# A change to a kernel

A Trainium2 kernel in Tile. Each change is traced through the code before it is run; then its result is given, and at the end why.

## The inputs

From the reference program:

~~~python
D_MODEL = 1024
BATCH = 1
SEQ = 1024
DEPTH = 1
MEM_LEN = 256
RMS_EPS = 1e-6
SB_HEADS = 16
SB_HEAD_DIM = 64
SB_WIDTH = SB_HEADS * SB_HEAD_DIM
SB_BLOCK = 128
SSM_EXPAND = 2
SSM_INNER = SSM_EXPAND * D_MODEL
SSM_HEAD_DIM = 64
SSM_HEADS = SSM_INNER // SSM_HEAD_DIM
SSM_GROUPS = 4
SSM_STATE = 128
SSM_CONV = 4
SSM_CHUNK = 128
SSM_CONV_DIM = SSM_INNER + 2 * SSM_GROUPS * SSM_STATE
XA_HEADS = 4
XA_HEAD_DIM = D_MODEL // XA_HEADS
FFN_HIDDEN = ((8 * D_MODEL + 767) // 768) * 256
IN_SIZES = (SB_WIDTH, SB_WIDTH, SB_WIDTH, SSM_INNER, SSM_CONV_DIM, SSM_HEADS, D_MODEL, D_MODEL)
IN_WIDTH = 3 * SB_WIDTH + SSM_INNER + SSM_CONV_DIM + SSM_HEADS + 2 * D_MODEL
kernel_name = "hybrid_stickbreak_ssd_gated_block"
_drawn_inputs = setup_inputs
def setup_inputs(seed: int = 0) -> dict:
    key = jax.random.key(seed)
    ks = jax.random.split(key, 32)
    f32 = jnp.float32
    def dense(k, shape, fan_in):
        return jax.random.normal(k, shape, f32) * (fan_in ** -0.5)
    def gain(k, shape):
        return 1.0 + 0.02 * jax.random.normal(k, shape, f32)
    dt0 = jnp.exp(jax.random.uniform(ks[5], (DEPTH, SSM_HEADS), f32,
                                     minval=math.log(1e-3), maxval=math.log(1e-1)))
    dt_bias = dt0 + jnp.log(-jnp.expm1(-dt0))
    a_log = jnp.log(jax.random.uniform(ks[6], (DEPTH, SSM_HEADS), f32, minval=1.0, maxval=16.0))
    return {
        "x": jax.random.normal(ks[0], (BATCH, SEQ, D_MODEL), f32),
        "mem": jax.random.normal(ks[1], (BATCH, MEM_LEN, D_MODEL), f32),
        "g_pre_mix": gain(ks[2], (DEPTH, D_MODEL)),
        "w_in": dense(ks[3], (DEPTH, D_MODEL, IN_WIDTH), D_MODEL),
        "conv_w": dense(ks[4], (DEPTH, SSM_CONV, SSM_CONV_DIM), SSM_CONV),
        "conv_b": 0.01 * jax.random.normal(ks[7], (DEPTH, SSM_CONV_DIM), f32),
        "dt_bias": dt_bias,
        "a_log": a_log,
        "d_skip": 1.0 + 0.1 * jax.random.normal(ks[8], (DEPTH, SSM_HEADS), f32),
        "g_ssm_norm": gain(ks[9], (DEPTH, SSM_INNER)),
        "w_br_att": dense(ks[10], (DEPTH, SB_WIDTH, D_MODEL), SB_WIDTH),
        "w_br_ssm": dense(ks[11], (DEPTH, SSM_INNER, D_MODEL), SSM_INNER),
        "w_mix_out": dense(ks[12], (DEPTH, D_MODEL, D_MODEL), D_MODEL),
        "g_post_mix": gain(ks[13], (DEPTH, D_MODEL)),
        "g_pre_xa": gain(ks[14], (DEPTH, D_MODEL)),
        "g_mem": gain(ks[15], (DEPTH, D_MODEL)),
        "w_xq": dense(ks[16], (DEPTH, D_MODEL, D_MODEL), D_MODEL),
        "w_xkv": dense(ks[17], (DEPTH, D_MODEL, 2 * D_MODEL), D_MODEL),
        "w_xo": dense(ks[18], (DEPTH, D_MODEL, D_MODEL), D_MODEL),
        "g_post_xa": gain(ks[19], (DEPTH, D_MODEL)),
        "g_pre_ffn": gain(ks[20], (DEPTH, D_MODEL)),
        "w_gu": dense(ks[21], (DEPTH, D_MODEL, 2 * FFN_HIDDEN), D_MODEL),
        "w_down": dense(ks[22], (DEPTH, FFN_HIDDEN, D_MODEL), FFN_HIDDEN),
        "g_post_ffn": gain(ks[23], (DEPTH, D_MODEL)),
    }
def setup_inputs(seed=0):
    import zlib
    import numpy as np
    out = dict(_drawn_inputs(seed))
    spreads = {}
    factors = {'conv_b': 6.044,
     'g_ssm_norm': 4.316,
     'g_post_mix': 3.446,
     'g_pre_xa': 4.465,
     'g_mem': 3.002,
     'g_post_xa': 12.957,
     'g_pre_ffn': 11.753,
     'g_post_ffn': 23.603}
    for name, (base, spread) in spreads.items():
        noise = np.random.default_rng([zlib.crc32(name.encode()), seed]).standard_normal(out[name].shape)
        drawn = base * np.exp(spread * noise) if base else spread * noise
        out[name] = __import__('jax').numpy.asarray(drawn.astype(out[name].dtype))
    for name, factor in factors.items():
        out[name] = (out[name] * factor).astype(out[name].dtype)
    return out
~~~

## The kernel

This version passes the check below. Parts that the changes do not touch are left out, as marked.

~~~python
from contextlib import ExitStack
import concourse.bass as bass
import concourse.tile as tile
from concourse import mybir
from concourse.masks import make_identity
from concourse._compat import with_exitstack
F32 = mybir.dt.float32
F32R = mybir.dt.float32r
BF16 = mybir.dt.bfloat16
AF = mybir.ActivationFunctionType
ALU = mybir.AluOpType
PSUM = bass.MemoryType.PSUM
DRAM = bass.MemoryType.DRAM
P = 128
S = 1024
D = 1024
KT = D // P
NCH = S // P
HALF = 512
EPS = 1e-6
C_Q, C_K, C_V, C_Z = 0, 1024, 2048, 3072
C_X, C_DT, C_GA = 5120, 8192, 8224
NH, HD = 16, 64
NG, GH = 4, 8
FFN = 2816
NF = FFN // P
ML = 256
FILL_LEFT, FILL_RIGHT = 96, 224
@with_exitstack
def hybrid_block(ctx, tc, a, out, dbg=None):
    nc = tc.nc
    V, A, G, T = nc.vector, nc.scalar, nc.gpsimd, nc.tensor
    def pool(stack, name, bufs=1, space=None, side=None):
        kw = {} if space is None else {"space": space}
        if side is not None:
            kw["side"] = side
        if space is not DRAM:
            kw["reuse_waits"] = "tile"
        return stack.enter_context(tc.tile_pool(name=name, bufs=bufs, **kw))
    uid = [0]
    def mk(pl, shape, dt, tag, bufs=None):
        uid[0] += 1
        kw = {} if bufs is None else {"bufs": bufs}
        return pl.tile(shape, dt, tag=tag, name=f"{tag}_{uid[0]}", **kw)
    dram = pool(ctx, "scratch", 1, DRAM)
    def scr(name, shape, dt=F32):
        return dram.tile(shape, dt, tag=name, name=name)
# ... lines 48 to 69 left out
    def hi_sb(o, i, eng=None):
        if eng is None:
            turn[0] += 1
            eng = "pa"[turn[0] % 2]
        if eng == "p":
            G.tensor_scalar(o, i, 1.0, 0.0, ALU.mult, ALU.add)
        elif eng == "v":
            V.tensor_copy(o, i)
        else:
            A.activation(o, i, AF.Copy)
    def lo_of(o, i, hi, eng=V):
        eng.tensor_tensor(o, i, hi.bitcast(F32), ALU.subtract)
    def mm3(ps, sh, sl, mh, ml, start, stop):
        first = T.matmul(ps, sh, mh, start=start, stop=False)
        T.matmul(ps, sh, ml, start=False, stop=False)
        T.matmul(ps, sl, mh, start=False, stop=stop)
        return first
    def load_split(wp, src, shape, rb=3, eng=None):
        raw = mk(wp, shape, F32, "wraw", bufs=rb)
        nc.sync.dma_start(raw, src)
        hi = mk(wp, shape, F32R, "whi")
        lo = mk(wp, shape, F32R, "wlo")
        hi_sb(hi, raw, eng)
        lo_of(lo, raw, hi)
        return hi, lo
    def colblock(w, c0, n=P):
        return w[:, c0:c0 + n].rearrange("(k p) f -> p k f", p=P)
    cp = pool(ctx, "const")
    ident = mk(cp, [P, P], F32, "ident")
# ... lines 99 to 101 left out
    def pcol(nm, k):
        c = P + rows[nm] + k
        return prmT[:, c:c + 1]
    def cw(t, f):
        return prmT[:, t * 24 + f:t * 24 + f + 1]
# ... lines 107 to 114 left out
    def filler(name, bytes_, side=None):
        mk(pool(ctx, name, side=side), [P, bytes_ // 4], F32, name)
    filler("fill_l", FILL_LEFT)
    filler("fill_r", FILL_RIGHT, "right")
    def rstd_of(ms):
        r = mk(stats, [P, 1], F32, "rstd")
        G.tensor_scalar(r, ms, EPS, None, ALU.add)
        G.tensor_tensor(r, r, mhalf, ALU.pow)
        return r
    def pre_norm(psp, xt, yt, gbc, outs):
        ms = mk(stats, [P, 1], F32, "ms")
        A.activation(yt, xt, AF.Square, scale=D ** -0.5, accum_out=ms)
        V.scalar_tensor_tensor(yt, xt, rstd_of(ms), gbc, ALU.mult, ALU.mult)
        for kh, (hi, lo) in enumerate(outs):
            pt = mk(psp, [P, 4, P], F32, "tr")
            for k in range(4):
                T.transpose(pt[:, k, :], yt[:, (kh * 4 + k) * P:(kh * 4 + k + 1) * P], ident)
            A.activation(hi, pt, AF.Copy)
            V.tensor_tensor(lo, pt, hi.bitcast(F32), ALU.subtract)
    def load_gain(pl, nm):
        t = mk(pl, [P, D], F32, nm)
        nc.sync.dma_start(t, a[nm][0].partition_broadcast(P))
        return t
    def winograd_weights(rawp, sfp, swp, loads, pool_ops=0):
        r0 = mk(rawp, [P, 4, 2, P], F32, "wr")
        r1 = mk(rawp, [P, 4, 2, P], F32, "wr")
        for r, kh in ((r0, 0), (r1, 1)):
            for dst, s in loads(r, kh):
                nc.sync.dma_start(dst, s)
        a11, a21, a12, a22 = r0[:, :, 0], r0[:, :, 1], r1[:, :, 0], r1[:, :, 1]
        s1, s2, s3, s4 = [mk(sfp, [P, 4, P], F32, "sf") for _ in range(4)]
        G.tensor_tensor(s1, a21, a22, ALU.add)
        G.tensor_tensor(s2, s1, a11, ALU.subtract)
        G.tensor_tensor(s3, a11, a21, ALU.subtract)
        G.tensor_tensor(s4, a12, s2, ALU.subtract)
        ws = []
        both = {}
        for i in ((6, 0, 1, 2, 3, 4, 5) if pool_ops else range(7)):
            both[i] = mk(swp, [P, 2, 4, P], F32R, "sw")
        for i, t in enumerate((a11, s1, s2, a12, s3, s4, a22)):
            w = both[i][:, 0], both[i][:, 1]
            on_pool = i < pool_ops
            hi_sb(w[0], t, "p" if on_pool else "a")
            lo_of(w[1], t, w[0], G if on_pool else V)
            ws.append(w)
        return ws
    def issue_behind(ins, mark):
        tc.add_manual_dep(ins.ins, mark.ins.name,
                          mybir.DependencyInfo(mybir.DependencyClass.NoSync, mybir.DependencyReason.DATA), reason="order")
    def behind(marks):
        st = ExitStack()
        for m in marks:
            st.enter_context(tc.issue_after(m.ins))
        return st
    def acc3(ps, w, b, first, last, tiles=None):
        for k in range(4):
            bh, bl = (b[0][:, k, :], b[1][:, k, :]) if tiles is None else tiles[k]
            T.matmul(ps, w[0][:, k, :], bh, start=first and k == 0, stop=False, skip_group_check=True)
            T.matmul(ps, w[0][:, k, :], bl, start=False, stop=False, skip_group_check=True)
            ins = T.matmul(ps, w[1][:, k, :], bh, start=False, stop=last and k == 3, skip_group_check=True)
        return ins
    ends = []
    def winograd_pair(psp, ws, hb, y, between=None):
        wa11, ws1, ws2, wa12, ws3, ws4, wa22 = ws
        pa_, pc_ = mk(psp, [P, HALF], F32, "mm"), mk(psp, [P, HALF], F32, "mm")
        acc3(pa_, wa11, hb["b11"], True, False)
        if between is not None:
            acc3(pc_, ws1, hb["t1"], True, False)
            pb_ = mk(psp, [P, HALF], F32, "mm")
            y = between(acc3(pb_, wa12, hb["b21"], True, True))
        A.activation(y[0][0], pa_, AF.Copy)
        if between is None:
            acc3(pc_, ws1, hb["t1"], True, False)
        A.activation(y[1][1], pc_, AF.Copy)
        acc3(pa_, ws2, hb["t2"], False, False)
        A.activation(y[0][1], pa_, AF.Copy)
        if between is None:
            pb_ = mk(psp, [P, HALF], F32, "mm")
            acc3(pb_, wa12, hb["b21"], True, True)
        V.tensor_tensor(y[0][0], y[0][0], pb_, ALU.add)
        acc3(pa_, ws3, hb["t3"], False, False)
        V.tensor_tensor(y[1][1], y[1][1], pa_, ALU.add)
        acc3(pc_, ws4, hb["b22"], False, True)
        V.tensor_tensor(y[0][1], y[0][1], pc_, ALU.add)
        ends.append(acc3(pa_, wa22, hb["t4"], False, True))
        return pa_
    HB = ("b11", "b21", "b22", "t1")
    HT = ("t2", "t3", "t4")
    LATE_GATES = 4
    with ExitStack() as pa:
        hp_ = pool(pa, "hT")
        hb = {n: tuple(mk(hp_, [P, 4, HALF], F32R, n + s) for s in "hl") for n in HB}
        pa2 = ExitStack()
        hp2_ = pool(pa2, "hT2")
        hb.update({n: tuple(mk(hp2_, [P, 4, HALF], F32R, n + s) for s in "hl") for n in HT[:1]})
        pz = ExitStack()
        rp = pool(pz, "zraw", 10, side="right")
        loads = []
        def block(r0, c0):
            ts = []
            for j in range(2):
                t = mk(rp, [P, 2, HALF], F32, "zr")
                loads.append(nc.sync.dma_start(t, w_in[r0 + j * 256:r0 + (j + 1) * 256, c0:c0 + HALF].rearrange("(k p) f -> p k f", p=P)))
                ts.append(t)
            return ts
        def blocks(c0):
            return block(0, c0), block(0, c0 + HALF), block(512, c0 + HALF), block(512, c0)
        with ExitStack() as p1:
            vh = pool(p1, "vsplit", 8)
            bt = pool(p1, "b12t", 3)
            dp = pool(p1, "dtu", 3)
            mp = pool(p1, "memp")
            gp = pool(p1, "gain")
            jp = pool(p1, "sqs", 2)
            t4 = pool(p1, "t4x0", 4)
            tt = pool(p1, "tcomb", 6)
            psp = pool(p1, "ps1", 2, PSUM)
            xts = {}
            def load_x(c):
                xts[c] = mk(t4, [P, D], F32, "x4") if c % 4 >= 2 else mk(rp, [P, 2, HALF], F32, "zr").rearrange("p a t -> p (a t)")
                return nc.sync.dma_start(xts[c], x_in[c * P:(c + 1) * P, :])
            load_x(0)
# ... lines 237 to 247 left out
            def columns():
                with behind([x_last]):
                    nc.sync.dma_start(dsk, a["d_skip"][0].partition_broadcast(P))
                    prm = [mk(mp, [P, P], F32, f"prm{i}") for i in range(2)]
# ... lines 252 to 256 left out
                pt = mk(psp, [P, 4, P], F32, "tr", bufs=5)
                for i, t in enumerate(prm):
                    T.transpose(pt[:, i, :], t, ident)
                A.activation(prmT, pt[:, 0:2].rearrange("p i f -> p (i f)"), AF.Copy)
# ... lines 261 to 263 left out
            def normed(c, eng):
                xt = xts[c]
                junk = mk(jp, [P, D], BF16, "junk")
                ms = mk(stats, [P, 1], F32, "ms")
                A.activation(junk, xt, AF.Square, scale=D ** -0.5, accum_out=ms)
                eng.scalar_tensor_tensor(xt, xt, rstd_of(ms), gx, ALU.mult, ALU.mult)
                return xt
            def turned(yt, kh):
                pt = mk(psp, [P, 4, P], F32, "tr", bufs=5)
                for k in range(4):
                    T.transpose(pt[:, k, :], yt[:, (kh * 4 + k) * P:(kh * 4 + k + 1) * P], ident)
                return pt
# ... lines 276 to 279 left out
                def put(nm, t, eng=V):
                    hi, lo = (x[:, :, cs] for x in hb[nm])
                    A.activation(hi, t, AF.Copy)
                    eng.tensor_tensor(lo, t, hi.bitcast(F32), ALU.subtract)
# ... lines 284 to 307 left out
            def put_v(pl, tag, c, i, x):
                vt = mk(pl, [P, HALF], F32, tag)
                A.activation(vt, x, AF.Copy)
                nc.sync.dma_start(v_d[1 + c * P:1 + (c + 1) * P, i * HALF:(i + 1) * HALF], vt)
            def first_products(c):
                cs = slice(c * P, (c + 1) * P)
                ps = mk(psp, [P, HALF], F32, "pv")
                for n, nm in enumerate(("b11", "b21")):
                    acc3(ps, [t[:, :, cs] for t in hb[nm]], None, n == 0, n == 1, wv[4 * n:4 * n + 4])
                    if n == 0:
                        A.activation(uv[c], ps, AF.Copy)
                put_v(bt, "b12", c, 0, ps)
            for c in range(4):
                chunk_pair(c)
                if c == 0:
                    columns()
                else:
                    first_products(c - 1)
                if c == 1:
                    with behind([x_last]):
                        a21, a22 = block(0, C_V + HALF), block(512, C_V + HALF)
            first_products(3)
            def dt_add(pt, terms, start):
                for n, (k0, nm) in enumerate(terms):
                    for k in range(4):
                        for j in range(2):
                            T.matmul(pt[0:64], wds[:, k0 + k, :], hb[nm][j][:, k, :], start=start and n == k == j == 0,
                                     stop=n == len(terms) - 1 and k == 3 and j == 1, skip_group_check=True)
            d11, d0, d1 = [mk(dp, [64, HALF], F32, "du") for _ in range(3)]
            pt = mk(psp, [P, HALF], F32, "pdt", bufs=1)
# ... lines 338 to 343 left out
            V.tensor_tensor(d1, d11, pt[0:64], ALU.add)
            for i, t in enumerate((d0, d1)):
                nc.sync.dma_start(dt_d[:, :, i * HALF:(i + 1) * HALF].rearrange("j h t -> (j h) t"), t)
            a11, a12 = block(0, C_V), block(512, C_V)
        hp3_ = pool(pa2, "hT3")
        hb.update({n: tuple(mk(hp3_, [P, 4, HALF], F32R, n + s) for s in "hl") for n in HT[1:]})
        with ExitStack() as p1:
# ... lines 351 to 360 left out
            def put_z(c, i, x):
                if c % 2 == 0:
                    two["t"] = mk(op, [P, S], F32, "zo")
                sg = two["t"][:, c % 2 * HALF:(c % 2 + 1) * HALF]
                A.activation(sg, x, AF.Sigmoid)
                V.tensor_tensor(sg, x, sg, ALU.mult)
                nc.sync.dma_start(zs_d[c * P:(c + 1) * P, i * HALF:(i + 1) * HALF], sg)
            def both(fn):
                for q in range(2):
                    fn(q)
            def product(ps, ts, nm, first, last, by_chunk=False):
                bh, bl = hb[nm]
                ws = []
# ... lines 374 to 380 left out
                for k, c in kc:
# ... lines 382 to 384 left out
                    T.matmul(ps[c], bh[:, k, cs], wl, start=False, stop=False, skip_group_check=True)
                    T.matmul(ps[c], bl[:, k, cs], wh, start=False, stop=last and k == 3, skip_group_check=True)
            def rest_of_v():
                def bank(x):
                    return [mk(psp, [P, HALF], F32, x) for _ in range(4)]
# ... lines 390 to 425 left out
            def dt_chain(load):
                aneg = mk(cp, [P, 1], F32, "aneg")
                with behind([x_last]):
                    for q in range(4):
                        nc.sync.dma_start(aneg[q * 32:(q + 1) * 32], a["a_log"][0].unsqueeze(1))
                A.activation(aneg, aneg, AF.Exp)
                QT = S // 4
# ... lines 433 to 435 left out
                for q in range(4):
                    for t, src in zip((u, e), (dt_d[0], dt_d[1])):
                        with behind([load]):
                            nc.sync.dma_start(t[q * 32:(q + 1) * 32], src[:, q * QT:(q + 1) * QT])
                    with behind([x_last]):
                        nc.sync.dma_start(dtb[q * 32:(q + 1) * 32], a["dt_bias"][0].unsqueeze(1))
                V.scalar_tensor_tensor(u, u, dtb, e, ALU.add, ALU.add)
# ... lines 443 to 465 left out
                for (src, dst), (hi, lo) in zip(((acs, sum_d), (key, key_d)), ((u, e), (q_, rc))):
                    hi, lo = hi.bitcast(F32R), lo.bitcast(F32R)
                    V.tensor_copy(hi, src)
                    lo_of(lo, src, hi)
                    for j, t in enumerate((hi, lo)):
                        for q in range(4):
                            nc.sync.dma_start(dst[j, :, q * QT:(q + 1) * QT], t[q * 32:(q + 1) * 32].bitcast(F32))
                nc.sync.dma_start(dts_d, dts)
            def store_v(c, i, x):
                nc.sync.dma_start(v_d[1 + c * P:1 + (c + 1) * P, i * HALF:(i + 1) * HALF], x)
            def token_major(j, c0, put, i0):
                a11, a21, a22, a12 = blocks(c0)
                if j == 1:
                    dt_chain(loads[-1])
                banks = ["ma", "mb"][::1 if j % 2 == 0 else -1]
                def bank(x):
                    return [mk(psp, [P, HALF], F32, banks[x]) for _ in range(4)]
# ... lines 483 to 485 left out
                E_ = G
# ... lines 487 to 531 left out
        acm = mk(dtp, [P, NCH, 32], F32, "acm")
        eam = mk(dtp, [P, NCH, 32], F32, "eam")
        wm = mk(dtp, [P, NCH, 32], F32, "wm")
        cdm = mk(dtp, [P, NCH, 32], F32, "cdm")
        with ExitStack() as p1:
            rp = pool(p1, "xraw", 3, side="right")
            sfp = pool(p1, "xsf", 4, side="right")
            swp = pool(p1, "xsw", 9, side="right")
            t4 = pool(p1, "t4b", 6)
            t2 = pool(p1, "t2c", 2)
            dts = mk(pool(p1, "dts"), [P, 2, S // 4], F32, "dts")
            psp = pool(p1, "psx0", 6, PSUM)
            ps1 = pool(p1, "ps1b", 2, PSUM)
            def adjacent(c0):
                def loads(r, kh):
                    yield r.rearrange("p k b f -> p k (b f)"), w_in[kh * 512:(kh + 1) * 512, c0:c0 + 2 * P].rearrange("(k p) f -> p k f", p=P)
                return loads
            pend, ripe = [], []
            def tail(f, acc):
                dst = xs_d[f // 4][:, (f % 4) * P:(f % 4 + 1) * P] if f < 16 else bt_d[f - 16]
                for half in range(2):
                    pt = mk(ps1, [P, HALF], F32, "tr")
                    for c in range(4):
                        cc = half * 4 + c
                        T.transpose(pt[:, c * P:(c + 1) * P], acc[:, cc * P:(cc + 1) * P], ident)
                    st = mk(t2, [P, HALF], F32, "b2")
                    A.activation(st, pt, AF.Copy)
                    nc.sync.dma_start(dst[half * HALF:(half + 1) * HALF].rearrange("(c p) f -> p c f", p=P),
                                      st.rearrange("p (c f) -> p c f", f=P))
            def conv(f, y):
                acc = mk(t4, [P, S], F32, "b4")
                A.activation(acc, y, AF.Identity, scale=cw(3, f), bias=pcol("conv_b", f))
                for sh in (1, 2, 3):
                    V.scalar_tensor_tensor(acc[:, sh:], y[:, :S - sh], cw(3 - sh, f), acc[:, sh:], ALU.mult, ALU.add)
                A.activation(y, acc, AF.Sigmoid)
                G.tensor_tensor(acc, acc, y, ALU.mult)
                if 16 <= f < 20:
                    nc.sync.dma_start(bf_d[f - 16], acc)
                if f >= 20:
                    nc.sync.dma_start(cf_d[f - 20], acc)
                else:
                    pend.append((f, acc))
            def gate(f, y):
                A.activation(y, y, AF.Sigmoid)
                nc.sync.dma_start(g_d[f * P:(f + 1) * P, :], y)
            def pair(c0, f, fin, npool):
                ws = winograd_weights(rp, sfp, swp, adjacent(c0), npool)
                y, ys = [], []
                def turns(third):
                    for t in ripe:
                        with behind([third]):
                            tail(*t)
                    ripe[:] = pend
                    pend.clear()
                    y.extend(mk(t4, [P, S], F32, "b4") for _ in range(2))
                    ys.extend([t[:, 0:HALF], t[:, HALF:S]] for t in y)
                    return ys
                p = winograd_pair(psp, ws, hb, None, turns)
                if f == gts[-1][1]:
                    for i, t in enumerate(ripe):
                        with behind(ends[-1:] if i == len(ripe) - 1 else []):
                            tail(*t)
                A.activation(ys[1][0], p, AF.Copy)
                fin(f, y[0])
                fin(f + 1, y[1])
            jobs = [(C_X + f * P, f, conv) for f in list(range(16, 24, 2)) + list(range(0, 16, 2))]
            gts = [(C_GA + f * P, f, gate) for f in range(0, 16 - LATE_GATES, 2)]
            order = [(-(-(i + 0.5) / len(l)), n, j) for n, l in enumerate((jobs, gts)) for i, j in enumerate(l)]
            order = [t[2] for t in sorted(order, key=lambda t: t[:2])]
            order.remove(gts[-1])
            order.append(gts[-1])
            def dt_columns():
                nc.sync.dma_start(dts, dts_d)
                for i, dst in enumerate((dtm, acm)):
                    src = dts[:, i]
                    ps = mk(ps1, [P, HALF], F32, "tr")
                    for j in range(2):
                        T.transpose(ps[:, j * P:(j + 1) * P], src[:, j * P:(j + 1) * P], ident)
                        V.tensor_copy(dst.rearrange("p (q j) h -> p j q h", j=2)[:, j],
                                      ps[:, j * P:(j + 1) * P].rearrange("p (q h) -> p q h", h=32))
                nc.sync.dma_start(end_d, acm[P - 1:P])
                nc.sync.dma_start(cdm, end_d[0].partition_broadcast(P))
                A.activation(eam, acm, AF.Exp)
                V.tensor_tensor(wm, cdm, acm, ALU.subtract)
                A.activation(wm, wm, AF.Exp)
                V.tensor_tensor(wm, wm, dtm, ALU.mult)
                A.activation(cdm, cdm, AF.Exp)
            for i, j in enumerate(order):
                if i == 2:
                    dt_columns()
                pair(*j, 3 if i == 0 else 0)
            b12 = tuple(mk(hp_, [P, 4, HALF], F32R, "t1" + s) for s in "hl")
            for i in range(2):
                raw = mk(rp, [P, 2, HALF], F32, "wr")
                nc.sync.dma_start(raw, hb_d[:, 2 * i:2 * i + 2])
                hi_sb(b12[0][:, 2 * i:2 * i + 2], raw, "a")
                lo_of(b12[1][:, 2 * i:2 * i + 2], raw, b12[0][:, 2 * i:2 * i + 2])
            quarters = [[hb["b11"], b12], [hb["b21"], hb["b22"]]]
            def hT(k, half):
                return tuple(t[:, k % 4, :] for t in quarters[k // 4][half])
        pa2.close()
        with ExitStack() as p2:
            wp = pool(p2, "w2", 2, side="right")
            vp = pool(p2, "vp", 2, side="right")
            t2 = pool(p2, "t2b", 2, side="right")
            cb_ = pool(p2, "cst2", 1, side="right")
            bp = pool(p2, "beta", 4, side="right")
            wt = pool(p2, "wt", 4, side="right")
            qk = pool(p2, "qk", 4, side="right")
            psm = pool(p2, "psm", 2, PSUM)
            psc = pool(p2, "psc", 3, PSUM)
            pst = pool(p2, "pst", 2, PSUM)
            psv = pool(p2, "psv", 1, PSUM)
            mask = mk(cb_, [P, S], BF16, "mask")
            V.memset(mask, 0.0)
            G.affine_select(mask[:, S - P:], mask[:, S - P:], [[-1, P]], ALU.is_gt, 1.0, base=0, channel_multiplier=1)
            marks, sig = [], []
            PIN = 8
            FQ = 1
            def dense(c0, evac):
                st = {}
                def first():
                    st["w"] = load_split(wp, colblock(w_in, c0), [P, KT, P], 1)
                def part(half, kk):
                    def run():
                        if kk == 0:
                            st["ps"] = mk(psm, [P, HALF], F32, "mm")
                        whi, wlo = st["w"]
                        for k in range(kk * FQ, kk * FQ + FQ):
                            ins = mm3(st["ps"], whi[:, k, :], wlo[:, k, :], *hT(k, half), k == 0, k == KT - 1)
                            if k == kk * FQ and len(marks) >= PIN:
                                issue_behind(ins, marks[-PIN])
                        if kk == KT // FQ - 1:
                            evac(st["ps"], half)
                    return run
                return [first] + [part(half, kk) for half in range(2) for kk in range(KT // FQ)]
            heads = {}
            def qk_proj(hp):
                for j in range(2):
                    heads[2 * hp + j] = {}
                def rooms(half, *names):
                    if half == 0:
                        for n in names:
                            for j in range(2):
                                heads[2 * hp + j][n] = mk(qk, [P, S], F32R, n)
                    sl = slice(half * HALF, (half + 1) * HALF)
                    return [heads[2 * hp + j][n][:, sl] for n in names for j in range(2)]
                def move(dst, src):
                    nc.sync.dma_start(dst.bitcast(F32), src.bitcast(F32))
                def ev_q(ps, half):
                    q0, q1 = rooms(half, "qs")
                    low = mk(t2, [P, HALF], F32R, "gt")
                    A.activation(q0, ps, AF.Copy)
                    A.activation(q1[HD:P], ps[HD:P], AF.Copy)
                    V.tensor_tensor(low, ps, q0.bitcast(F32), ALU.subtract)
                    move(q0[HD:P], low[0:HD])
                    move(q1[0:HD], low[HD:P])
                def ev_k(ps, half):
                    h0, h1, l0, l1 = rooms(half, "kh", "kl")
                    low = mk(t2, [P, HALF], F32R, "gt")
                    A.activation(h0, ps, AF.Copy)
                    A.activation(h1[HD:P], ps[HD:P], AF.Copy)
                    V.tensor_tensor(low, ps, h0.bitcast(F32), ALU.subtract)
                    move(h0[HD:P], h0[0:HD])
                    move(h1[0:HD], h1[HD:P])
                    for j, l in enumerate((l0, l1)):
                        for r in (l[0:HD], l[HD:P]):
                            move(r, low[j * HD:(j + 1) * HD])
                return dense(C_Q + hp * P, ev_q), dense(C_K + hp * P, ev_k)
            def gate_proj(gi):
                def ev(ps, half):
                    gt = mk(t2, [P, HALF], F32, "gt")
                    A.activation(gt, ps, AF.Sigmoid)
                    nc.sync.dma_start(g_d[gi * P:(gi + 1) * P, half * HALF:(half + 1) * HALF], gt)
                return dense(C_GA + gi * P, ev)
# ... lines 707 to 720 left out
            def scores(h, half, tb, ns_):
                def run():
                    hd = heads[h]
                    if half == 0 and tb == 0:
                        differences(h)
                    b = half * 4 + tb
                    L = (b + 1) * P
                    nt = mk(bp, [P, (half + 1) * HALF], F32, f"n{half}")
                    ns_.append(nt)
                    for s0 in range(0, L, HALF):
                        s1 = min(L, s0 + HALF)
                        ps = mk(psc, [P, HALF], F32, "sc")[:, :s1 - s0]
                        T.matmul(ps, hd["qs"][:, b * P:(b + 1) * P], hd["kh"][:, s0:s1], start=True, stop=False)
                        marks.append(T.matmul(ps, hd["qs"][:, b * P:(b + 1) * P], hd["kl"][:, s0:s1], start=False, stop=True))
                        sig.append(A.activation(nt[:, s0:s1], ps, AF.Sigmoid, scale=-(HD ** -0.5)))
                    V.tensor_tensor_scan(nt[:, 0:L][:, ::-1], nt[:, 0:L][:, ::-1], mask[:, S - L:][:, ::-1], 1.0, ALU.mult, ALU.max)
                return run
            LAG = 3
            def values(h, half, ns_):
                st = {}
                ni = 4 * (half + 1)
                def tr(i):
                    t0 = max(0, i - 4 * half)
                    pt = mk(pst, [P, HALF], F32, "tr")
                    for tb in range(t0, 4):
                        T.transpose(pt[:, tb * P:(tb + 1) * P], ns_[tb][:, i * P:(i + 1) * P], ident)
                    wh = mk(wt, [P, HALF], F32R, "wth")
                    wl = mk(wt, [P, HALF], F32R, "wtl")
                    A.activation(wh[:, t0 * P:], pt[:, t0 * P:], AF.Identity, bias=mone)
                    V.scalar_tensor_tensor(wl[:, t0 * P:], pt[:, t0 * P:], -1.0, wh[:, t0 * P:].bitcast(F32), ALU.add, ALU.subtract)
                    st[i] = (wh, wl, t0 * P)
                def av(i):
                    if i == 0:
                        st["po"] = mk(psv, [P, HALF], F32, "av")
                    po, vt = st["po"], heads[h]["v"]
                    wh, wl, off = st[i]
                    T.matmul(po[:, off:], vt[:, i, :], wh[:, off:], start=i == 0, stop=False)
                    marks.append(T.matmul(po[:, off:], vt[:, i, :], wl[:, off:], start=False, stop=i == ni - 1))
                    if i == ni - 1:
                        o = mk(t2, [P, HALF], F32, "oT")
                        A.activation(o, po, AF.Copy)
                        for j in range(2):
                            nc.sync.dma_start(o_d[j][h * HD:(h + 1) * HD, half * HALF:(half + 1) * HALF], o[j * HD:(j + 1) * HD])
                def step(i):
                    def run():
                        if i < ni:
                            tr(i)
                        if i >= LAG:
                            av(i - LAG)
                    return run
                return [step(i) for i in range(ni + LAG)]
            def interleave(*lists):
                items = []
                for n, (l, a0, a1) in enumerate(lists):
                    for i, f in enumerate(l):
                        items.append((a0 + (a1 - a0) * (i + 0.5) / len(l), n, f))
                for _, _, f in sorted(items, key=lambda t: t[:2]):
                    f()
            def qk_quanta(hp):
                if hp >= NH // 2:
                    return [[]] * 4
                q, k = qk_proj(hp)
                n = KT // FQ + 1
                return [q[:n], q[n:] + k[:1], k[1:n], k[n:]]
# ... lines 785 to 787 left out
            NM = 2 * NH
# ... lines 789 to 792 left out
            for m in range(NM):
                h, half = m // 2, m % 2
                hp, r = m // 4, m % 4
                s1 = [scores((m + 1) // 2, (m + 1) % 2, tb, ns_[m + 1]) for tb in range(4)] if m + 1 < NM else []
                if r == 3:
                    nxt = qk_quanta(hp + 2)
                dn = nxt[(r + 1) % 4]
                if m >= NM - 5:
                    n = -(-len(late) // (NM - m))
                    dn, late = late[:n], late[n:]
                interleave((values(h, half, ns_[m]), 0, 1), (s1, 0, 0.7), (dn, 0, 1))
            sig_last = sig[-1:]
    accp = pool(ctx, "a8", 4)
    with behind(sig_last):
        A.activation(warm, mone, AF.Exp)
    acc_ = [mk(accp, [P, 2, S], F32, "a8") for _ in range(4)]
    acc = [acc_[f // 2][:, f % 2, :] for f in range(KT)]
    p3b = ExitStack()
    with ExitStack() as p3:
        AHEAD = 2
# ... lines 813 to 826 left out
        def bc(t, c, g, n=HD):
            return t[:, c, g * GH:(g + 1) * GH].unsqueeze(2).to_broadcast([P, GH, n])
        def v3(t, n=HD):
            return t.rearrange("p (h d) -> p h d", d=n)
# ... lines 831 to 839 left out
        def memory_load(m):
            xt = mk(wr, [P, D], F32, "wraw")
            nc.sync.dma_start(xt, a["mem"][0][m * P:(m + 1) * P, :])
            ms = mk(stats, [P, 1], F32, "ms")
            A.activation(mlo.rearrange("p k t -> p (k t)")[:, m * D:(m + 1) * D], xt, AF.Square, scale=D ** -0.5, accum_out=ms)
            mem_x.append((xt, rstd_of(ms)))
        def memory(m):
            xt, r = mem_x[m]
            V.scalar_tensor_tensor(xt, xt, r, gm, ALU.mult, ALU.mult)
            for kh in range(2):
                pt = mk(ps, [P, 4, P], F32, "mm", bufs=2)
                for k in range(4):
                    T.transpose(pt[:, k, :], xt[:, (kh * 4 + k) * P:(kh * 4 + k + 1) * P], ident)
                ks, cs = slice(kh * 4, kh * 4 + 4), slice(m * P, (m + 1) * P)
                A.activation(mh[:, ks, cs], pt, AF.Copy)
                V.tensor_tensor(mlo[:, ks, cs], pt, mh[:, ks, cs].bitcast(F32), ALU.subtract)
# ... lines 856 to 859 left out
        NROW, HEADS, ONES, PAIRS, LARGE = 2, 32, 0, 64, 2.0 ** 127
# ... lines 861 to 865 left out
        before, within = mk(t4, [P, GH, P], F32, "s4"), mk(t4, [P, GH, P], F32, "s4")
# ... lines 867 to 937 left out
        def states(n):
# ... lines 939 to 945 left out
            if c == 0:
                A.activation(state, pst_, AF.Copy)
            else:
                G.tensor_tensor(v3(state), v3(gd["state"]), bc(cdm, c, g), ALU.mult)
                V.tensor_tensor(state, state, pst_, ALU.add)
# ... lines 951 to 1001 left out
        def halves():
            return mk(wp, [P, 4, 2, HALF], F32R, "bw")
        brw = {}
        def branch_load(g, fh, kk):
            if (g, fh) not in brw:
                brw[g, fh] = halves()
            w = brw[g, fh]
            raw = mk(wr, [P, 2, HALF], F32, "wraw")
            r0 = g * HALF + kk * 2 * P
            nc.sync.dma_start(raw, a["w_br_ssm"][0][r0:r0 + 2 * P, fh * HALF:(fh + 1) * HALF].rearrange("(k p) f -> p k f", p=P))
            for j in range(2):
                k = 2 * kk + j
                gain = pcol("g_ssm_norm", g * 4 + k)
                A.activation(w[:, k, 0], raw[:, j], AF.Copy, scale=gain)
                V.scalar_tensor_tensor(w[:, k, 1], raw[:, j], gain, w[:, k, 0].bitcast(F32), ALU.mult, ALU.subtract)
        def branch(g, half, f):
            oh, ol = grp[g]["oh", half], grp[g]["ol", half]
            sl = slice(half * HALF, (half + 1) * HALF)
            w = brw[g, f // 4]
            fs = slice(f % 4 * P, (f % 4 + 1) * P)
            pb = mk(ps, [P, HALF], F32, "mm", bufs=2)
            for k in range(4):
                mm3(pb, w[:, k, 0, fs], w[:, k, 1, fs], oh[:, k, :], ol[:, k, :], k == 0, k == 3)
            if g == 0:
                A.activation(acc[f][:, sl], pb, AF.Copy)
            else:
                V.tensor_tensor(acc[f][:, sl], acc[f][:, sl], pb, ALU.add)
        halves()
        def mem_quanta():
            st = {"n": 0}
            def two_loads(src, k):
                i = st["n"] % 2
                st["n"] += 1
                if i == 0:
                    st["room"] = halves().rearrange("p a b t -> p (a b t)")
                raw = mk(wr, [P, D], F32, "wraw")
                nc.sync.dma_start(raw.rearrange("p (k f) -> p k f", k=k), src)
                hi, lo = [st["room"][:, (2 * i + j) * D:(2 * i + j + 1) * D] for j in range(2)]
                hi_sb(hi, raw, "a")
                lo_of(lo, raw, hi)
                return [x.rearrange("p (k f) -> p k f", k=k) for x in (hi, lo)]
            def kload(f):
                def run():
                    st["w", f] = two_loads(colblock(a["w_xkv"][0], f * P), KT)
                return run
            def kpart(f, q):
                def run():
                    if q == 0:
                        st["p"] = mk(ps, [P, HALF], F32, "mm", bufs=2)
                    for k in range(2 * q, 2 * q + 2):
                        whi, wlo = st["w", f]
                        i = mm3(st["p"][:, :ML], whi[:, k, :], wlo[:, k, :], mh[:, k, :], mlo[:, k, :], k == 0, k == KT - 1)
                        if k == 2 * q and len(marks) > 1:
                            issue_behind(i, marks[-2])
                    if q == 3:
                        o = mk(wr, [P, D], F32, "wraw")[:, :ML]
                        A.activation(o, st["p"][:, :ML], AF.Copy)
                        nc.sync.dma_start(kT_d[:, f, :], o)
                return run
            def vload(n, kk):
                def run():
                    src = a["w_xkv"][0][kk * 256:(kk + 1) * 256, D + n * HALF:D + (n + 1) * HALF].rearrange("(k p) f -> p k f", p=P)
                    st["v", n, kk] = two_loads(src, 2)
                return run
            def vpart(n, kk, m):
                def run():
                    if kk == 0:
                        st["pv", m] = mk(ps, [P, HALF], F32, "mm", bufs=2)
                    for r in range(2):
                        k = 2 * kk + r
                        whi, wlo = st["v", n, kk]
                        ms_ = slice(m * P, (m + 1) * P)
                        i = mm3(st["pv", m], mh[:, k, ms_], mlo[:, k, ms_], whi[:, r, :], wlo[:, r, :], k == 0, k == KT - 1)
                        if r == 0 and len(marks) > 1:
                            issue_behind(i, marks[-2])
                    if kk == 3:
                        o = mk(wr, [P, D], F32, "wraw")[:, :HALF]
                        A.activation(o, st["pv", m], AF.Copy)
                        nc.sync.dma_start(vx_d[m * P:(m + 1) * P, n * HALF:(n + 1) * HALF], o)
                return run
            loads = [kload(f) for f in range(KT)] + [vload(n, kk) for n in range(2) for kk in range(4)]
            parts = [[kpart(f, q) for q in range(4)] for f in range(KT)] + [[vpart(n, kk, m) for m in range(2)] for n in range(2) for kk in range(4)]
            yield loads[0]
            yield loads[1]
            for i, ps_ in enumerate(parts):
                if i + 2 < len(loads):
                    yield loads[i + 2]
                yield from ps_
# ... lines 1090 to 1092 left out
        NQ = len(mq)
        def mem_work(upto):
            while mq and NQ - len(mq) < upto:
                mq.pop(0)()
        MEM_SPAN = 8
        NN = NG * NCH
        loads = {}
        for g in range(NG):
            for i, (fh, kk) in enumerate(((0, 0), (0, 1), (1, 0), (1, 1))):
                loads.setdefault(g * NCH + AHEAD + 3 + i, []).append((g, fh, kk))
        todo = []
        for n in range(-AHEAD, NN + 2):
# ... lines 1105 to 1119 left out
            if 0 <= n - 2 < NN:
                flip(n - 2)
                if (n - 2) % 4 == 3:
                    g, c = divmod(n - 2, NCH)
                    fs = list(range(KT)) if c == 3 else list(range(4, KT)) + list(range(4))
                    todo += [(n + 2, lambda g=g, hf_=c // 4, f=f: branch(g, hf_, f)) for f in fs]
    def big_weight(wb, w, npool=0):
        wh, wl = [], []
        for k in range(KT):
            raw = mk(wb, [P, D], F32, "wraw", bufs=2)
            nc.sync.dma_start(raw, w[k * P:(k + 1) * P, :])
            both = mk(wb, [P, 2, D], F32R, f"bw{k}", bufs=1)
            wh.append(both[:, 0, :])
            wl.append(both[:, 1, :])
            hi_sb(wh[k], raw, "p" if k < npool else None)
            lo_of(wl[k], raw, wh[k], G if k < npool else V)
        return wh, wl
    x1 = ExitStack()
    with ExitStack() as p4:
        op = pool(p4, "oatt")
        t2 = pool(p4, "t2m", 6)
        wp = pool(p4, "w4", 2)
        oh, ol = [[mk(op, [P, S], F32R, f"{n}{k}") for k in range(KT)] for n in ("oh", "ol")]
        def branch_weights(f):
            raw, hi, lo = [mk(wp, [P, KT, P], t, n) for t, n in ((F32, "wraw"), (F32R, "whi"), (F32R, "wlo"))]
            load = nc.sync.dma_start(raw, colblock(a["w_br_att"][0], f * P))
            hi_sb(hi, raw, "a" if f == 0 else None)
            lo_of(lo, raw, hi)
            return hi, lo, load
# ... lines 1149 to 1183 left out
    AFTER_M, AFTER_O = 5, 5
# ... lines 1185 to 1214 left out
    def quad(pl, tag):
        return [tuple(mk(pl, [P, 4, HALF], F32R, tag) for _ in range(2)) for _ in range(2)]
    def wq_load(rawp, tag, src, rb=None, eng=None):
        raw = mk(rawp, [P, KT, P], F32, tag, rb)
        nc.sync.dma_start(raw, src)
        hi = mk(wq, [P, KT, P], F32R, "qhi")
        lo = mk(wq, [P, KT, P], F32R, "qlo")
        hi_sb(hi, raw, eng)
        lo_of(lo, raw, hi)
        return hi, lo
    def proj(w, act):
        pq = mk(psp, [P, HALF], F32, "mm")
        for k in range(KT):
            hi, lo = act[k // 4]
            mm3(pq, w[0][:, k, :], w[1][:, k, :], hi[:, k % 4, :], lo[:, k % 4, :], k == 0, k == KT - 1)
        return pq
# ... lines 1231 to 1291 left out
        def turn_(half, h):
            for mt in range(2):
                pt = mk(psp, [P, HALF], F32, "tr")
                for ci in range(4):
                    T.transpose(pt[:, ci * P:(ci + 1) * P], prob[half * 4 + ci][:, h, mt * P:(mt + 1) * P], ident)
                hi, lo = mk(pp, [P, HALF], F32R, "pTh"), mk(pp, [P, HALF], F32R, "pTl")
                A.activation(hi, pt, AF.Copy)
                V.tensor_tensor(lo, pt, hi.bitcast(F32), ALU.subtract)
                pT[half, h, mt] = hi, lo
        def mix(half, h, out):
            for d in range(2):
                kk = 2 * h + d
                po = mk(psp, [P, HALF], F32, "mm")
                for mt in range(2):
                    mm3(po, vh[mt][:, kk * P:(kk + 1) * P], vl[mt][:, kk * P:(kk + 1) * P], *pT[half, h, mt], mt == 0, mt == 1)
                hi, lo = out[kk // 4]
                A.activation(hi[:, kk % 4, :], po, AF.Copy)
                V.tensor_tensor(lo[:, kk % 4, :], po, hi[:, kk % 4, :].bitcast(F32), ALU.subtract)
# ... lines 1310 to 1335 left out
    NSTD, NFIRST = 2, 2
# ... lines 1337 to 1339 left out
    with ExitStack() as q4:
# ... lines 1341 to 1345 left out
        def gated(f, half, gate, up):
            sg = mk(t2, [P, HALF], F32, "t2")
            A.activation(sg, gate, AF.Sigmoid)
            V.tensor_tensor(sg, sg, gate, ALU.mult)
            V.tensor_tensor(sg, sg, up, ALU.mult)
            nc.sync.dma_start(gu_d[f * P:(f + 1) * P, half * HALF:(half + 1) * HALF], sg)
        def standard(f):
            ws = wgu if f == 0 else [wq_load(rp, "wr", colblock(w_gu, c0 + f * P)) for c0 in (0, FFN)]
            for half in range(2):
                gate, up = pre if f == half == 0 else [proj(w, hf[half]) for w in ws]
                gated(f, half, gate, up)
        b11, b21 = hf[0]
        b12, b22 = hf[1]
        t1, t2_, t3 = [tuple(mk(pl, [P, 4, HALF], F32R, tag) for _ in range(2))
                       for pl, tag in ((h2, "h2"), (h2, "h2"), (tx, "tx"))]
        def whole(pair, k, eng):
            t = mk(t2, [P, HALF], F32, "t2")
            eng.tensor_tensor(t, pair[0][:, k, :].bitcast(F32), pair[1][:, k, :].bitcast(F32), ALU.add)
            return t
        def split(t, pair, k):
            hi_sb(pair[0][:, k, :], t, "a")
            lo_of(pair[1][:, k, :], t, pair[0][:, k, :])
        def combos(k):
            x11, x12, x22 = [whole(b, k, V) for b in (b11, b12, b22)]
            V.tensor_tensor(x11, x12, x11, ALU.subtract)
            split(x11, t1, k)
            V.tensor_tensor(x12, x22, x12, ALU.subtract)
            split(x12, t3, k)
            V.tensor_tensor(x22, x22, x11, ALU.subtract)
            split(x22, t2_, k)
# ... lines 1376 to 1386 left out
        def strassen(f):
            def loads(r, kh):
                for b in range(2):
                    yield r[:, :, b], w_gu[kh * 512:(kh + 1) * 512, b * FFN + f * P:b * FFN + (f + 1) * P].rearrange("(k p) f -> p k f", p=P)
            y = [[mk(t2, [P, HALF], F32, "t2"), mk(t2, [P, HALF], F32, "t2")], [None, mk(t2, [P, HALF], F32, "t2")]]
            p = winograd_pair(psp, winograd_weights(rp, sfp, swp, loads), hw, y)
            gated(f, 0, y[0][0], p)
            gated(f, 1, y[0][1], y[1][1])
# ... lines 1395 to 1397 left out
    with ExitStack() as q5:
        NB, NO, NS = 4, 6, 5
# ... lines 1400 to 1408 left out
        def banks():
            bank[0] ^= 1
            return [mk(psp, [P, HALF], F32, "dn" + "ab"[bank[0]]) for _ in range(4)]
        def rows(t, f, n=1):
            return t[f * P:(f + n) * P, :].rearrange("(j p) s -> p j s", p=P)
        def whole_rows(raws):
            r = []
            for raw in raws:
                o = mk(lastp, [P, 2, S], F32R, "ol")
                hi_sb(o[:, 0], raw, "a")
                lo_of(o[:, 1], raw, o[:, 0])
                r.append((o[:, 0], o[:, 1]))
            return r
        def plain(ps, tiles, c, n, start, stop=True):
            cs, ns = slice(c * P, (c + 1) * P), slice(n * HALF, (n + 1) * HALF)
            for i, (g, w) in enumerate(tiles):
                for j, (x, y) in enumerate(((g[0], w[0]), (g[0], w[1]), (g[1], w[0]))):
                    T.matmul(ps, x[:, cs], y[:, ns], start=start and i == j == 0, stop=stop and i == len(tiles) - 1 and j == 2,
                             skip_group_check=True)
# ... lines 1428 to 1448 left out
        def group(fs, first, end=None):
# ... lines 1450 to 1467 left out
            E_ = V if first else G
            def tmp():
                return mk(sfp, [P, 2, HALF], F32, "sf")
# ... lines 1471 to 1542 left out
            def top(c, added):
                if c > 0:
                    finish(c - 1, [added])
                done(c, 0)
                rstd_c(c)
            product(pb_, "2", True, False, [(0, 0)], lambda ps, c: plain(ps, tiles, c, 0, False), top)
            pd_ = banks_of(bank[0])
            def bottom(c, added):
                finish(4 + c - 1, [added])
                done(4 + c, 0)
                plain(pd_[c], tiles, 4 + c, 1, True)
                add_to(4 + c, 1, pd_[c])
                done(4 + c, 1)
                rstd_c(4 + c)
            product(pa_, "4", False, False, [(1, 0)], lambda ps, c: plain(ps, tiles, 4 + c, 0, False), bottom)
            finish(NCH - 1, [])
        def banks_of(b):
            return [mk(psp, [P, HALF], F32, "dn" + "ab"[b]) for _ in range(4)]
        def add_to(c, n, ps):
            y = yac[c][:, n * HALF:(n + 1) * HALF]
            return V.tensor_tensor(y, y, ps, ALU.add)
        mss, rs, xts3 = {}, {}, {}
        def done(c, n):
            y = yac[c][:, n * HALF:(n + 1) * HALF]
            mss[c, n] = mk(stats, [P, 1], F32, "ms")
            A.activation(mk(jp, [P, HALF], BF16, "junk"), y, AF.Square, scale=D ** -0.5, accum_out=mss[c, n])
            V.tensor_tensor(y, y, gpost[:, n * HALF:(n + 1) * HALF], ALU.mult)
        def rstd_c(c):
            if c % 2 == 0:
                xts3[c // 2] = mk(rw, [P, 2, D], F32, ["gr", "dr"][c // 2 % 2])
                nc.sync.dma_start(xts3[c // 2], rows(x3_d, c, 2))
            r = rs[c] = mk(stats, [P, 1], F32, "rstd")
            G.tensor_scalar(r, mss[c, 0], mss[c, 1], EPS, ALU.add, ALU.add)
            G.tensor_tensor(r, r, mhalf, ALU.pow)
        def finish(c, marks):
            xt, r = xts3[c // 2][:, c % 2], rs[c]
            for n in range(2):
                ns = slice(n * HALF, (n + 1) * HALF)
                with behind(marks):
                    V.scalar_tensor_tensor(xt[:, ns], yac[c][:, ns], r, xt[:, ns], ALU.mult, ALU.add)
                nc.sync.dma_start(out[0][c * P:(c + 1) * P, ns], xt[:, ns])
        def last_tiles():
            f = NF - 2
            raws = mk(rw, [P, 2, S], F32, "gr"), mk(rw, [P, 2, D], F32, "dr")
            for r, src in zip(raws, (gu_d, w_dn)):
                nc.sync.dma_start(r, rows(src, f, 2))
            return [whole_rows([r[:, j] for r in raws]) for j in range(2)]
# ... lines 1590 to 1597 left out
_INS = ["x", "mem", "g_pre_mix", "w_in", "conv_w", "conv_b", "dt_bias", "a_log", "d_skip", "g_ssm_norm",
        "w_br_att", "w_br_ssm", "w_mix_out", "g_post_mix", "g_pre_xa", "g_mem", "w_xq", "w_xkv", "w_xo",
        "g_post_xa", "g_pre_ffn", "w_gu", "w_down", "g_post_ffn"]
def kernel(**inputs):
# ... lines 1602 to 1608 left out
    for name in _INS:
        v = _np.ascontiguousarray(inputs[name])
        arrays[f"in_{name}_dram"] = v
        args[name] = nc.dram_tensor(f"in_{name}_dram", v.shape, _mybir.dt.from_np(v.dtype), kind="ExternalInput").ap()
    out = nc.dram_tensor("out_0_dram", (1, S, D), F32, kind="ExternalOutput").ap()
# ... lines 1614 to 1618 left out
~~~

## The check

Each version is built for the chip and then run in the instruction-level simulator with its race detector on. The run must end, and the outputs must be finite and agree with the reference within bounds. A version can fail by a data race, a semaphore race, a deadlock, NaN or inf, wrong values, a read of memory that it has not written, or a refusal by the build. The simulator fills memory that was never written with NaN and refuses most reads of bytes that still belong to an earlier tile. Tile gives a tile its slot at its first write; tiles of one tag take their slots in the order in which the code first writes them, while other ready work may be reordered; a deadlock over slots is found when the kernel is built.

## Change 1, to the kernel above

~~~diff
--- before.py
+++ after.py
@@ -173,7 +173,7 @@
             T.matmul(ps, w[0][:, k, :], bl, start=False, stop=False, skip_group_check=True)
             ins = T.matmul(ps, w[1][:, k, :], bh, start=False, stop=last and k == 3, skip_group_check=True)
         return ins
-    ends = []
+    ends, held = [], []
     def winograd_pair(psp, ws, hb, y, between=None):
         wa11, ws1, ws2, wa12, ws3, ws4, wa22 = ws
         pa_, pc_ = mk(psp, [P, HALF], F32, "mm"), mk(psp, [P, HALF], F32, "mm")
@@ -186,6 +186,9 @@
         if between is None:
             acc3(pc_, ws1, hb["t1"], True, False)
         A.activation(y[1][1], pc_, AF.Copy)
+        for run in held:
+            run()
+        held.clear()
         acc3(pa_, ws2, hb["t2"], False, False)
         A.activation(y[0][1], pa_, AF.Copy)
         if between is None:
@@ -574,7 +577,7 @@
             def gate(f, y):
                 A.activation(y, y, AF.Sigmoid)
                 nc.sync.dma_start(g_d[f * P:(f + 1) * P, :], y)
-            def pair(c0, f, fin, npool):
+            def pair(c0, f, fin, npool, hold=False):
                 ws = winograd_weights(rp, sfp, swp, adjacent(c0), npool)
                 y, ys = [], []
                 def turns(third):
@@ -591,9 +594,14 @@
                     for i, t in enumerate(ripe):
                         with behind(ends[-1:] if i == len(ripe) - 1 else []):
                             tail(*t)
-                A.activation(ys[1][0], p, AF.Copy)
-                fin(f, y[0])
-                fin(f + 1, y[1])
+                def finals():
+                    A.activation(ys[1][0], p, AF.Copy)
+                    fin(f, y[0])
+                    fin(f + 1, y[1])
+                if hold:
+                    held.append(finals)
+                else:
+                    finals()
             jobs = [(C_X + f * P, f, conv) for f in list(range(16, 24, 2)) + list(range(0, 16, 2))]
             gts = [(C_GA + f * P, f, gate) for f in range(0, 16 - LATE_GATES, 2)]
             order = [(-(-(i + 0.5) / len(l)), n, j) for n, l in enumerate((jobs, gts)) for i, j in enumerate(l)]
@@ -619,7 +627,7 @@
             for i, j in enumerate(order):
                 if i == 2:
                     dt_columns()
-                pair(*j, 3 if i == 0 else 0)
+                pair(*j, 3 if i == 0 else 0, i == len(order) - 2)
             b12 = tuple(mk(hp_, [P, 4, HALF], F32R, "t1" + s) for s in "hl")
             for i in range(2):
                 raw = mk(rp, [P, 2, HALF], F32, "wr")
~~~

### Trace

1. The diff, hunk by hunk.
   - Hunk 1 adds a Python list `held` beside `ends`.
   - Hunk 2 runs and clears `held` in `winograd_pair`, after the copy of `pc_` into `y[1][1]` and before `acc3(pa_, ws2, ...)`.
   - Hunk 3 gives `pair` a flag `hold`.
   - Hunk 4 wraps the copy of bank `p` and the two `fin` calls in `finals`. With `hold` that closure is stored, otherwise it is called. It touches tag "mm" (6 banks), tag "b4" (6 slots), and the lists `pend` and `ripe`.
   - Hunk 5 sets `hold` for index `len(order) - 2`.

2. Which pair is held? `jobs` has 12 entries, with f = 16, 18, 20, 22, 0, 2, ..., 14. `gts` has f = 0, 2, 4, 6, 8, 10, since `16 - LATE_GATES` is 12. The sort keys are (i+0.5)/12 and (i+0.5)/6. The last keys are 0.875 (job 10, f=12), 0.917 (gate f=10) and 0.958 (job 11, f=14). The gate f=10 is removed and appended. So `order` has 18 entries and ends with conv 12, conv 14, gate 10. Index 16 is held, which is conv 14, and index 17 is gate 10. The first pair (index 0) runs `finals` at once, as does a middle pair such as index 8.

3. Do the closure's names still point at the right objects when it runs later? `p`, `ys`, `y`, `f` and `fin` are locals of that call of `pair`. `ys` was filled by `turns` of the same call. The later call has its own locals, so `finals` still copies the bank of conv 14 into the second tile of conv 14. The names are sound.

4. Do the banks suffice? Pool `psx0` has 6 slots of "mm". A pair takes `pa_`, `pc_` and `pb_`. Conv 14 keeps `pa_` until `A.activation(ys[1][0], p, AF.Copy)`, now inside gate 10. Gate 10 takes three more: at most 3 + 3 = 6 banks, of which `pc_` and `pb_` of conv 14 are released by its own adds. The held copy comes before any further "mm" tile in that pool. No cycle over banks arises.

5. Do the "b4" slots suffice? At the held point the tiles of interest are y of conv 14 (2), y of gate 10 (2) and the accumulators of conv 12 and 13 (2), which makes six. `conv(14)` and `conv(15)` want two more. The accumulators 12 and 13 are freed by their `tail`, which `turns` of gate 10 issues in `for t in ripe`, before gate 10's y is written and before `held` runs. Those tails need transposes behind `third`, "tr" banks, "b2" slots, copies on ScalarE and their stores, all earlier in program order. The two new tiles can therefore be placed, and no slot deadlock shows.

6. Are the held instructions legal, and are they ordered against their neighbours? They are the same instructions as before: ScalarE reads PSUM, VectorE works in SBUF, and `G.tensor_tensor(acc, acc, y, ALU.mult)` touches SBUF only. The Trainium skill's PSUM page forbids GpSimd only PSUM, and none is used there. Tile tracks the bank accesses. In program order the copy of `p` on ScalarE now follows gate 10's `y[1][1]` copy. On TensorE the next product into gate 10's `pa_` waits for the copy of `y[0][0]`, a different bank from `p`. Nothing new collides.

7. The lists remain. `conv` does more than compute: for f < 20 it ends in `pend.append((f, acc))`. The only transposes and stores to `xs_d` come from `tail`, called in `turns` over `ripe` and, when `f == gts[-1][1]`, after `winograd_pair`, again over `ripe`. `pend` moves to `ripe` only in `ripe[:] = pend` within `turns`. Does the delayed append still meet that move?

8. The old order, by hand:
   - Conv 12's finals leave `pend` = [12, 13].
   - Conv 14's `turns` moves these to `ripe`, and its finals put [14, 15] in `pend`.
   - Gate 10's `turns` tails 12 and 13, and sets `ripe` = [14, 15].
   - The test f == 10 then tails 14 and 15.

9. The new order, by hand:
   - Conv 12's finals leave `pend` = [12, 13].
   - Conv 14's `turns` gives `ripe` = [12, 13] and `pend` empty; its finals are only stored.
   - Gate 10 calls `between(...)`, which is `turns`. It tails 12 and 13, then runs `ripe[:] = pend` with `pend` empty, so `ripe` = [].
   - Only afterwards, past the copy of `y[1][1]`, does `for run in held` execute. It appends 14 and 15 to `pend`.
   - Gate 10's test f == 10 holds, but the loop runs over the empty `ripe`.
   - Gate 10's finals append nothing, because `gate` has no append.

10. Is there a later drain? After the loop come `b12`, `quarters` and `hT`, then the end of the `with` block. No printed line calls `turns` or `tail` again. Later uses of `winograd_pair` in `strassen` find `held` empty. The conv f=10 pair also satisfies f == 10, but it runs earlier and then `ripe` holds 8 and 9; it repeats their tails and never reaches 14 or 15.

11. What memory is missing? For f = 14, `dst = xs_d[14 // 4][:, 256:384]`, and for f = 15 it is `xs_d[3][:, 384:512]`. Both halves of all 1024 rows are absent. That is 1024 x 256 floats of DRAM scratch with no writer. `xs_d` is the token-major x of SSM group 3, whose 8 heads of 64 columns fill 512 columns; the last four heads are lost. The loads of `xs_d` are in left-out lines (`prep` or `operands`). Since these are real channels of the scan and `tail` is their only visible store, the reader of group 3 takes them. No data dependency replaces the missing store, so the fault does not depend on the schedule.

12. How does it show? The bytes belong to a scratch tile and were never written, so the simulator holds NaN there. The load is a read of unwritten memory. The read comes before any comparison of values.

13. Weighing: names, banks, slots and engine rules close. The certain fault is the lost tails of 14 and 15, because `turns` empties `pend` before `held` refills it. The forecast is a failure on reading the unwritten half of `xs_d[3]`; NaN on the way is the neighbouring description of the same event, and the read comes first.

Verdict before the run: it reads memory that it has not written, or goes out of bounds (chance of passing: 3 in 100).

### Result

The version produced NaN or inf.

~~~text
NonfiniteError: xs_d3_60 has 32768 nan elements, 50%
~~~

## Trying a fix

Step 9 found this: the tails of 14 and 15 are lost. In `xs_d3_60`, 128 rows of their 256 columns are 32768 elements, 50% of a 128 x 512 read. The last drain must take what `held` appended to `pend`; mending it there keeps the hold.

~~~diff
--- before.py
+++ after.py
@@ -592,4 +592,6 @@
                 p = winograd_pair(psp, ws, hb, None, turns)
                 if f == gts[-1][1]:
+                    ripe.extend(pend)
+                    pend.clear()
                     for i, t in enumerate(ripe):
                         with behind(ends[-1:] if i == len(ripe) - 1 else []):
~~~

At gate 10 `ripe` becomes [14, 15] after `held` has run, so both tails are issued. At conv 10 `pend` is empty and nothing changes. Six "b4" slots cover two y tiles of conv 14, two of gate 10 and two accumulators, once the tails of 12 and 13 free theirs. The held copy frees its bank before gate 10 ends. The remaining risk is a reordering over "b4" slots or a fault that the NaN hid; both look small. Chance of passing: 90 in 100.

The patched version passed the check.

The run confirms that the tails of 14 and 15 reach the program once the last drain takes `pend`; the patched version was not run on a chip. The patch cures the fault and gives up nothing of the hold. A drain in `pair` after the final `finals` would be another place. That the message counts a 128 x 512 read is a guess at a left-out load, which the pass does not settle.

## Why change 1 failed

The deciding rule comes from the code: `pend` and `ripe` are changed while the program is being built, so an entry appended after the last drain emits nothing. In the original kernel the undelayed `finals` filled `pend` before the last `turns`. A chip would be harmed too (not run): the stores are absent from the program, so the scan would use whatever bytes the scratch held.

The trace in hindsight. The cause was right, but the form of the failure was not: an unwritten-memory read was forecast and the check reported NaN. Step 9 decided it.

Step 10 is false: "then `ripe` holds 8 and 9; it repeats their tails". The gate pair before conv 10 moves 8 and 9 to `ripe`; conv 10's `turns` tails them and sets `ripe` from an empty `pend`. So `ripe` is empty and nothing repeats.

Step 13 finds the missing stores. Its ranking of the two classes, and with it the verdict, is wrong: the check reports the unwritten bytes as `NonfiniteError`, not as a read of unwritten memory. Step 1 has a small slip: `finals` reaches `pend` through `conv`, but it never touches `ripe`.

Step 11 inferred the reader from left-out lines; the message settles that `xs_d[3]` is involved. The closings in steps 4 and 5 on banks and slots fit the patched version, which keeps the hold and passes.

To carry over. When a change postpones a build-time closure that appends to a work list, replay the list by hand through the last drain and check that every late entry is still emitted.
